# A change to a kernel

A Trainium2 kernel in raw Bass for eight cores. Each change is traced through the code before it is run; then its result is given, and at the end why.

## The inputs

From the reference program:

~~~python
D_MODEL = 2048
BATCH = 8
SEQ = 2048
DEPTH = 1
CHUNK = 64
SUB_CHUNK = 16
N_SUB = CHUNK // SUB_CHUNK
A_HEADS = 8
A_HEAD_DIM = 128
A_WIDTH = A_HEADS * A_HEAD_DIM
B_HEADS = 4
B_KEY_DIM = 128
B_VAL_DIM = 256
B_KEY_WIDTH = B_HEADS * B_KEY_DIM
B_VAL_WIDTH = B_HEADS * B_VAL_DIM
GK_RANK = 16
GATE_LOGIT_NORMALIZER = 16.0
IN_WIDTH = 4 * A_WIDTH + 2 * B_KEY_WIDTH + 2 * B_VAL_WIDTH + GK_RANK + 2 * D_MODEL
FFN_HIDDEN = -(-(8 * D_MODEL) // (3 * 256)) * 256
N_MOD = 6
EPS = 1e-6
kernel_name = "hgrn2_gla_parallel_hybrid_adaln"
def setup_inputs(seed: int = 0) -> dict:
    key = jax.random.key(seed)
    ks = jax.random.split(key, 20)
    D, L = D_MODEL, DEPTH
    def nrm(k, shape, s):
        return jax.random.normal(k, shape, jnp.float32) * s
    return {
        "x": nrm(ks[0], (BATCH, SEQ, D), 1.0),
        "c": nrm(ks[1], (BATCH, D), 1.0),
        "w_ada": nrm(ks[2], (L, D, N_MOD * D), 0.5 * D ** -0.5),
        "b_ada": nrm(ks[3], (L, N_MOD * D), 0.01),
        "norm1_w": 1.0 + nrm(ks[4], (L, D), 0.02),
        "w_in": nrm(ks[5], (L, D, IN_WIDTH), D ** -0.5),
        "w_gk2": nrm(ks[6], (L, GK_RANK, B_KEY_WIDTH), GK_RANK ** -0.5),
        "b_gk2": nrm(ks[7], (L, B_KEY_WIDTH), 0.01),
        "lb_param": nrm(ks[8], (L + 1, A_WIDTH), 0.5),
        "a_norm_w": 1.0 + nrm(ks[9], (L, A_HEAD_DIM), 0.02),
        "b_norm_w": 1.0 + nrm(ks[10], (L, B_VAL_DIM), 0.02),
        "w_up_a": nrm(ks[11], (L, A_WIDTH, D), A_WIDTH ** -0.5),
        "w_up_b": nrm(ks[12], (L, B_VAL_WIDTH, D), B_VAL_WIDTH ** -0.5),
        "w_o": nrm(ks[13], (L, D, D), D ** -0.5),
        "norm2_w": 1.0 + nrm(ks[14], (L, D), 0.02),
        "w_ffn_in": nrm(ks[15], (L, D, 2 * FFN_HIDDEN), D ** -0.5),
        "w_ffn_out": nrm(ks[16], (L, FFN_HIDDEN, D), FFN_HIDDEN ** -0.5),
        "final_norm_w": 1.0 + nrm(ks[17], (D,), 0.02),
    }
~~~

## The kernel

This version passes the check below. Parts that the changes do not touch are left out, as marked.

~~~python
import numpy as np
import concourse.bass as bass
import concourse.mybir as mybir
from concourse.bass_utils import run_bass_kernel_spmd
from contextlib import ExitStack
F32 = mybir.dt.float32
BF16 = mybir.dt.bfloat16
AF = mybir.ActivationFunctionType
ALU = mybir.AluOpType
D = 2048
T = 2048
ST = 1024
# ... lines 13 to 19 stand in the diff
SM_N2 = 112
SM_NF = 128
SM_LB0 = 144
SM_LB1 = 152
SM_ANW = 160
SM_BNW = 161
SM_BGK = 163
SM_C = 167
SM_LO = 183
NSM = 184
WOF = 16 * KB
HT = 44 * KB
MG = 76 * KB
Y = 108 * KB
Z = 140 * KB
class Count:
    def __init__(self, sem):
        self.sem, self.n, self.value = sem, 0, {}
    def up(self, *key):
        self.n += 1
        self.value[key] = self.n
        return self.sem, 1
    def landed(self, *key):
        self.n += 16
        self.value[key] = self.n
        return self.sem, 16
class Still:
    def matmul(self, *a, **k):
        return self
    transpose = activation = tensor_tensor = tensor_scalar = scalar_tensor_tensor = matmul
    tensor_copy = tensor_tensor_scan = memset = dma_start = then_inc = matmul
class Engine:
    def __init__(self, e):
        self.e, self.met = e or Still(), {}
        self.counting = e is None
    def wait_ge(self, count, *key):
        if self.counting:
            return
        v = count.value[key]
        if self.met.get(count, 0) < v:
            self.e.wait_ge(count.sem, v)
            self.met[count] = v
class Banks:
    def __init__(self, K):
        self.K, self.free = K, {}
    def take(self, pe, b, key, *free):
        if b in self.free:
            pe.wait_ge(*self.free[b])
        self.free[b] = free
        self.K.bank[key] = b
        return self.K.ps[b]
    def hold(self, b, *free):
        self.free[b] = free
class Plan:
    pass
def half(t, hf):
    return t[:, hf * 512:hf * 512 + 512]
def col(t, i):
    return t[:, i:i + 1]
def blocks(t, c):
    return t.rearrange("p (n t) -> p n t", t=c)
def mac(pe, p, pairs, first=True, last=True, again=False):
    ins = None
    for i, (w, r) in enumerate(pairs):
        ins = pe.e.matmul(p, w, r, start=first and i == 0, stop=last and i == len(pairs) - 1, skip_group_check=again)
    return ins
def chunk(w, k):
    return w[:, k * 128:k * 128 + 128]
def plan(nc, es):
    K = Plan()
    def din(name, shape):
        return nc.dram_tensor(name, list(shape), F32, kind="ExternalInput").ap()
    K.xT = din("xT", [16, 128, T])
    K.smalls_d = din("smalls", [128, NSM])
    K.c_d = din("c_row", [1, D])
    K.wgk2_d = din("wgk2", [128, 512])
    K.wgkl_d = din("wgkl", [128, 512])
    K.cst_d = din("cst", [128, 384])
    K.w_adc_d = din("w_ada_c", [32, 128, 2048])
    K.w_ada_d = din("w_ada_l", [64, 128, 2048])
    K.w_in_d = din("w_in_l", [56, 128, 2048])
    K.w_m_d = din("w_m_l", [16, 128, 4096])
    K.w_v_d = din("w_v_l", [16, 128, 2048])
    K.w_upa_d = din("w_upa_l", [16, 128, 1024])
    K.w_upb_d = din("w_upb_l", [16, 128, 1024])
    K.w_o_d = din("w_o_l", [8, 128, 2048])
    K.w_op_d = din("w_op_l", [4, 128, 4096])
    K.w_fi_d = din("w_fi_l", [44, 128, 4096])
    K.w_fp_d = din("w_fp_l", [3, 8, 128, 3072])
    K.w_fo_d = din("w_fo_l", [16, 128, 1024])
    K.outT = nc.dram_tensor("outT", [16, 128, T], F32, kind="ExternalOutput").ap()
    SB = es.enter_context(nc.sbuf_tensor("SB", [128, 207 * KB // 4], F32))
    PS = [es.enter_context(nc.psum_tensor(f"PS{i}", [128, 512], F32)) for i in range(8)]
    K.ps = [p[:, :] for p in PS]
    K.psb = [p[:, :].bitcast(BF16) for p in PS]
# ... lines 115 to 118 left out
    K.sb = sb
    at = [0]
# ... lines 121 to 124 left out
    K.cst = const(384, BF16)
    K.ident, K.m64, K.m128 = K.cst[:, 0:128], K.cst[:, 128:256], K.cst[:, 256:384]
    K.cm64, K.cm128 = const(512, BF16), const(512, BF16)
    K.onesA, K.onesB, K.onesD = const(128, BF16), const(128, BF16), const(128, F32)
    K.smalls = const(NSM, F32)
    at[0] = (at[0] + 511) // 512 * 512
    K.pers = [const(128, F32) for _ in range(8)] + [const(256, F32) for _ in range(4)]
    K.modr, K.mod = const(96, F32), const(96, F32)
    K.a1, K.a2, K.gt1h, K.bsc1 = [const(16, F32) for _ in range(4)]
    K.alpha, K.beta, K.nbeta, K.lbt = [const(8, F32) for _ in range(4)]
    K.nbgk = const(4, F32)
    K.ebl = [const(16, F32) for _ in range(3)]
    assert at[0] <= 15 * KB, at[0]
    K.slot = [sb(WOF + i * 4096, 2048, BF16) for i in range(6)]
    K.pair = [sb(WOF + i * 8192, 4096, BF16) for i in range(3)]
    K.hT = [sb(HT + 2 * KB * k, 1024, BF16) for k in range(16)]
    K.mg = [sb(MG + 2 * KB * k, 1024, BF16) for k in range(16)]
    K.yT = [sb(Y + 2 * KB * k, 1024, BF16) for k in range(16)]
    K.xres = [sb(Z + 4 * KB * k if k < 8 else Y + 4 * KB * (k - 8), 1024, F32) for k in range(16)]
    K.cond = sb(40 * KB, 2048, BF16)
    K.c_row = sb(MG + 24 * KB, 2048, F32, parts=1)
    K.onesr = sb(206 * KB, 128, F32, parts=1)
    K.ccol = sb(MG + 20 * KB, 16, BF16)
    K.adar = [sb(172 * KB + 4 * KB * i, 2048, BF16) for i in range(8)]
    K.xall = [sb(Y + 4 * KB * k, 1024, F32) for k in range(16)]
    K.rs0 = sb(MG, 1024, F32)
    K.q0 = [sb(MG + 4 * KB + 4 * KB * i, 1024, F32) for i in range(4)]
    K.eighth = [sb(WOF + 8 * KB + 2 * KB * i, 1024, BF16) for i in range(8)]
    K.part = {}
    for i, c in enumerate(EARLY):
        K.part[c] = sb((MG + 18 * KB + 4 * KB * i) if 0 < i < 3 else Y + 4 * KB * max(0, i - 2), 1024, F32)
    K.th = [sb(MG + 2 * KB * i, 512, F32) for i in range(2)]
    K.b = [sb(MG + 4 * KB + 2 * KB * i, 512, F32) for i in range(2)]
    K.eb = [sb(MG + 8 * KB + 2 * KB * i, 512, F32) for i in range(3)]
    K.enb = [sb(MG + 14 * KB + 2 * KB * i, 512, F32) for i in range(2)]
    K.sq = [sb(MG + 18 * KB + 2 * KB * i, 512, F32) for i in range(2)]
    K.wgk2 = sb(MG + 22 * KB, 512, F32)
    K.wgkl = sb(MG + 24 * KB, 512, BF16)
    K.wg = [sb(MG + 25 * KB, 512, BF16), sb(MG + 26 * KB, 512, BF16)]
    K.gkl = [sb(MG + 27 * KB, 512, BF16), sb(MG + 28 * KB, 512, BF16)]
    K.gkh = sb(MG + 29 * KB, 512, BF16)
    K.adax = [sb(MG + 22 * KB, 2048, BF16), sb(MG + 18 * KB, 2048, BF16)]
    K.yt = [sb(192 * KB, 512, F32), sb(MG + 30 * KB, 512, F32)]
    K.v = [sb(194 * KB, 4096, BF16), sb(Z + 10 * KB, 4096, BF16)]
    K.B0 = [sb(172 * KB + 2 * KB * i, 1024, BF16) for i in range(3)]
    K.B2 = [sb(178 * KB + 2 * KB * i, 1024, BF16) for i in range(3)]
    K.B5 = [sb(Z + 2 * KB * i, 1024, BF16) for i in range(3)]
    K.B1 = [sb(202 * KB + 2 * KB * i, 1024, BF16) for i in range(2)]
    K.B4 = [sb(184 * KB + 2 * KB * i, 1024, BF16) for i in range(4)]
    K.S = [sb(Z + 18 * KB + 2 * KB * i, 512, F32) for i in range(3)]
    K.Sbf = [sb(Z + 24 * KB + KB * i, 512, BF16) for i in range(4)]
    K.B7 = [sb(Z + 28 * KB + KB * i, 512, BF16) for i in range(2)]
    K.B8 = [sb(Z + 30 * KB + KB * i, 512, BF16) for i in range(2)]
    K.rs = [sb(Z + 6 * KB + 2 * KB * i, 512, F32) for i in range(2)]
    K.tha = [sb(172 * KB + 2 * KB * i, 512, F32) for i in range(2)]
    K.thb = [sb(176 * KB + 2 * KB * i, 512, F32) for i in range(4)]
    K.pa = [sb(184 * KB + 2 * KB * i, 512, F32) for i in range(4)]
    K.pb = [sb(192 * KB + 2 * KB * i, 512, F32) for i in range(2)]
    K.ms = [sb(196 * KB + 2 * KB * i, 1024, BF16) for i in range(4)]
    K.upw = [sb(Z + (24 + 2 * n) * KB, 1024, BF16) for n in range(4)]
    K.mnew = [sb(Z + KB * i, 512, BF16) for i in range(24)]
    K.accD = sb(HT, 1024, F32)
    K.rsD = sb(190 * KB, 1024, F32)
    K.dq = [sb(HT + 8 * KB + 2 * KB * i, 512, F32) for i in range(3)]
    K.dt = [sb(182 * KB + 2 * KB * i, 512, F32) for i in range(4)]
    K.os = [sb(194 * KB + 2 * KB * i, 1024, BF16) for i in range(4)]
    K.ot = [sb(o * KB, 512, F32) for o in (188, 190, 192, 74)]
    K.onew = [[sb(o + KB * i, 512, BF16) for i in range(8)] for o in (HT + 14 * KB, HT + 22 * KB, 172 * KB, 180 * KB)]
    K.wextra = [sb(o, 2048, BF16) for o in (202 * KB, HT + 4 * KB)]
    K.actT = [sb(172 * KB + 2 * KB * j, 1024, BF16) for j in range(12)]
    K.ft = [sb(196 * KB + 2 * KB * i, 512, F32) for i in range(4)]
# ... lines 196 to 229 left out
def late(s, c):
    return s == 0 and c in EARLY
RIGHTS = (8, 48, 4, 40)
def head_steps(s, positions=False):
# ... lines 234 to 269 left out
    def front_a(i):
# ... lines 271 to 286 left out
        for hf in range(2):
            event(at + 10 + 3 * hf, 'scan', n, hf)
            event(at + 23 + 2 * hf, 'b0', n, hf)
            event(at + 28 + 2 * hf, 'k1', n, hf)
            event(max(at + 32, pos[0]) + 5 + hf, 'b2', n, hf)
        block('g', n, 24 + i, 'sg')
    def front_b(i):
# ... lines 294 to 302 left out
        for hf in range(2):
            event(at + 26 + 8 * hf, 'bk', n, hf, 36 + i)
            event(at + 36 + 8 * hf, 'k1', n, hf)
        block('q', n, 32 + i, 'bq')
        block('g', n, 48 + 2 * i, 'sg')
        block('g2', n, 49 + 2 * i, 'sg2')
    vstart = 0
    for i in range(8):
        n = 12 * s + i
        if not (s == 0 and i == 1):
            front_a(i)
        if s == 0 and i == 0:
            front_a(1)
        if i % 4 == 0:
            vstart = values(4 * s + i // 4)
            base = max(base, vstart + 104)
        else:
            base = max(base, pos[0])
        tail(n, A, 12)
        base += 96
    piece(('gkl', s, 0), 4)
    event(pos[0], 'gc', s, 0)
    piece(('gkl', s, 1), 4)
    event(pos[0], 'gc', s, 1)
    for i in range(4):
        n = 12 * s + 8 + i
        if i % 2 == 0:
            vstart = values(4 * s + 2 + i // 2)
            base = max(base, vstart + 80)
        front_b(i)
        base = max(base, pos[0])
        tail(n, LAST_B, 16)
        base += 128
    if s == 0:
        for at in HEAD_ADAS:
            event(at, 'ada', 0)
    else:
        for i, x in enumerate(FINAL):
            event(20 + 5 * i if i < 16 else 10 * i - 60, 'final', *x)
    for i in range(4):
        event(base - 8 + RIGHTS[0] * i, 'rights', s, i)
        event(base + RIGHTS[1] + RIGHTS[2] * i, 'rights2', s, i)
    event(base + RIGHTS[3], 'mw', s)
    for fc in range(2):
        for row in range(2):
            for hf in range(2):
                piece(('m', s, fc, row, hf, 0), 8)
                piece(('m', s, fc, row, hf, 1), 8)
                event(pos[0], 'mt', s, fc, row, hf)
        for hf in range(2):
            piece(('ua', s, fc, hf), 8)
            event(pos[0], 'pa', s, fc, hf)
    for hf in range(2):
        piece(('ub', s, 0, hf), 8)
        event(pos[0], 'pb', s, 0, hf)
    out.sort()
    return [(pos, step) if positions else step for pos, _, _, step in out]
def side(n):
    return n % 12 < 8
def geometry(n):
    return (64, 128, 1, 8, 4) if side(n) else (128, 256, 2, 4, 2)
def vplace(n):
    s, i = divmod(n, 12)
    return (4 * s + i // 4, (i % 4) * 128) if i < 8 else (4 * s + 2 + (i - 8) // 2, (i % 2) * 256)
def state(K, n, c):
    gs, dv = geometry(n)[4], geometry(n)[1]
    return K.S[(4 * n + c // gs) % 3][:, (c % gs) * dv:(c % gs) * dv + dv]
def sbf(K, n, c):
    gs, dv = geometry(n)[4], geometry(n)[1]
# ... lines 372 to 377 stand in the diff
    for j in range(4):
        p = banks.take(pe, 4 + j, ('cond', j), K.act, 'cond', j)
        pe.e.matmul(p, K.onesr, K.c_row[:, j * 512:j * 512 + 512], start=True, stop=True).then_inc(*K.pe.up('cond', j))
    def modulation(n):
        w = K.adar[n % 8]
# ... lines 383 to 390 stand in the diff
        pe.wait_ge(K.act, 'square', k)
        for hf in range(2):
            if k == 0:
                pe.wait_ge(K.dve, 'ones')
                banks.take(pe, hf, ('norm', hf), K.act, 'rs0', hf)
            pe.e.matmul(K.ps[hf], K.onesD, half(K.q0[k % 4], hf), start=k == 0, stop=k == 15).then_inc(*K.pe.up('norm', k, hf))
    def first(kc):
        for j, c in enumerate((8, 0)):
            for hf in range(2):
                if kc == 0:
                    pe.wait_ge(K.d_slot[j], 'w', c)
                    banks.take(pe, 2 * j + hf, ('fq'[j], 0, hf), K.act, ('th', 'sq')[j], 0, hf)
                pe.wait_ge(K.act, 'hT', kc, hf)
                ins = pe.e.matmul(K.ps[2 * j + hf], chunk(K.slot[j], kc), half(K.hT[kc], hf), start=kc == 0, stop=kc == 15)
                if kc == 15:
                    ins.then_inc(*K.pe.up('fq'[j], 0, hf))
    done = [0]
# ... lines 408 to 415 stand in the diff
            p = banks.take(pe, 4 + done[0] % 3, ('early', m, hf), K.dve, 'early', m, hf)
            mac(pe, p, [(chunk(w, k - k0), half(K.hT[k], hf)) for k in range(k0, k1)]).then_inc(*K.pe.up('early', m, hf))
            done[0] += 1
    for kc in range(16):
        if kc:
            modulation(2 * kc)
# ... lines 422 to 430 stand in the diff
        ring[0] += 1
        return banks.take(pe, (ring[0] - 1) % 4, key, *free)
    tails = [0]
    def take_tail(key, *free):
        tails[0] += 1
        return banks.take(pe, 4 + (tails[0] - 1) % 4, key, *free)
    freed_by = {'f': 'th', 'q': 'sq', 'g': 'sg', 'g2': 'sg2'}
    if s == 0:
        pe.wait_ge(K.d_const[2], 'cst')
    for step in head_steps(s):
        kind = step[0]
        if kind in ('f', 'q', 'g', 'g2', 'k'):
            _, n, hf, c, part = step
            w = K.slot[K.w['w', s, c]]
            if part == 0:
                pe.wait_ge(K.d_slot[K.w['w', s, c]], 'w', s, c)
                if s == 1:
                    pe.wait_ge(K.act, 'next', 15, hf)
                if kind == 'k' or kind == 'q' and not side(n):
                    p = take((kind, n, hf), K.dve, 'b' + kind, n, hf)
                else:
                    p = take((kind, n, hf), K.act, freed_by[kind], n, hf)
            p = K.ps[K.bank[kind, n, hf]]
            ins = mac(pe, p, [(chunk(w, k), half(K.hT[k], hf)) for k in range(8 * part, 8 * part + 8)], part == 0, part == 1)
            if part:
                ins.then_inc(*K.pe.up(kind, n, hf))
        elif kind == 'late':
            _, name, n, hf, c = step
            w = K.slot[K.w['w', s, c]]
            pe.wait_ge(K.d_slot[K.w['w', s, c]], 'w', s, c)
            p = take((name, n, hf), K.dve, 'late', name, n, hf)
            mac(pe, p, [(chunk(w, k - E2), half(K.hT[k], hf)) for k in range(E2, 16)]).then_inc(*K.pe.up(name, n, hf))
        elif kind == 'v':
            _, gi, tb, part = step
            if part == 0:
                take(('v', gi, tb), K.dve, 'v', gi, tb)
            p = K.ps[K.bank['v', gi, tb]]
            for i in (2 * part, 2 * part + 1):
                slot = K.w['v', gi, i]
                pe.wait_ge(K.d_slot[slot], 'v', gi, i)
                ins = mac(pe, p, [(K.hT[4 * i + j][:, tb * 128:tb * 128 + 128], K.slot[slot][:, j * 512:j * 512 + 512])
                                  for j in range(4)], i == 0, i == 3)
                if i == 3 or tb == 7:
                    ins.then_inc(*K.pe.up('v', gi, tb, i))
        elif kind == 'gkl':
            hf = step[2]
            pe.wait_ge(K.d_const[4], 'wgkl', s)
            p = take((kind, s, hf), K.dve, 'gkl', s, hf)
            for k in range(16):
                ins = pe.e.matmul(p[32 * (k % 4):32 * (k % 4) + 32, :], K.wgkl[:, k * 32:k * 32 + 32], half(K.hT[k], hf),
                                  start=k < 4, stop=k >= 12, tile_position=(0, 32 * (k % 4)))
            ins.then_inc(*K.pe.up(kind, s, hf))
        elif kind == 'gp':
            _, n, hf = step
            i = n % 12 - 8
            p = take((kind, n, hf), K.act, 'gl', n, hf)
            pe.wait_ge(K.dve, 'gkl', s, hf)
            mac(pe, p, [(chunk(w, i), K.gkl[hf]) for w in K.wg]).then_inc(*K.pe.up(kind, n, hf))
        elif kind == 'T':
            n = step[1]
            take_tail((kind, n), K.act, 'B5', n)
            p = K.psb[K.bank[kind, n]]
            pe.wait_ge(K.dve, 'k1', n, 1)
            for b in range(8):
                ins = pe.e.transpose(chunk(p, b), chunk(K.B1[n % 2], b), K.ident)
            ins.then_inc(*K.pe.up(kind, n))
        elif kind == 'sc':
            _, n, hf = step
            p = take_tail((kind, n, hf), K.dve, 'B7', n, hf)
            pe.wait_ge(K.dve, 'b2', n, hf)
            for j in range(4):
                b = 4 * hf + j
                ins = pe.e.matmul(chunk(p, j), chunk(K.B0[n % 3], b), chunk(K.B2[n % 3], b), start=True, stop=True)
# ... lines 504 to 517 left out
        elif kind == 'o':
# ... lines 519 to 522 left out
            for ec in range(ne):
                p = take_tail((kind, n, hf, ec), K.dve, 'y', n, hf)
                pe.wait_ge(K.dve, 'state', n, hf)
                for j in range(4):
                    b = 4 * hf + j
                    pe.e.matmul(chunk(p, j), v[:, b * 512 + vcol + ec * 128:b * 512 + vcol + ec * 128 + 128],
                                chunk(K.B7[hf], j), start=True, stop=False)
                    for cc in range(128 // C):
                        c = (128 // C) * b + cc
                        ins = pe.e.matmul(p[:, j * 128 + cc * C:j * 128 + cc * C + C], chunk(sbf(K, n, c), ec),
# ... lines 533 to 535 left out
        elif kind == 'nm':
# ... lines 537 to 540 left out
            mac(pe, p, [(K.onesA if ne == 1 else K.onesB, K.B8[hf if ne == 1 else ec]) for ec in range(ne)]
# ... lines 542 to 551 left out
        if step in NORM3:
            hf = NORM3.index(step)
            tensor_norm(K, pe, banks, 6 + hf, K.acc3, hf, ('norm3', 0, hf), (K.dve, 'addo', 0, 15, hf, 'sum'),
                        (K.act, 'rs3', 0, hf))
def plain(K, pe, wp, row, acts, hf, p, part, key, made=None):
    hk = len(acts) // 2
    blk = ((3, 1), (2, 0))[row]
    if made:
        for i, k in enumerate(H2_ORDER[8 * part:8 * part + 8]):
            made(k)
            ins = mac(pe, p, [(chunk(wp, blk[k % 2] * hk + k // 2), half(acts[k], hf))], part == 0 and i == 0, part == 1 and i == 7)
        ins.then_inc(*K.pe.up(*key, *((part,) if part == 0 else ())))
        return
    for g in (2 * part, 2 * part + 1):
        mac(pe, p, [(chunk(wp, blk[k % 2] * hk + k // 2), half(acts[k], hf)) for k in range(4 * g, 4 * g + 4)],
            g == 0, g == 3).then_inc(*K.pe.up(*key, *((g,) if g < 3 else ())))
def tensor_up(K, pe, take, s, kind, fc, hf):
# ... lines 569 to 578 left out
    mac(pe, p, [(chunk(w, k), half(y[k], hf)) for k in range(8)]).then_inc(*K.pe.up(kind, s, fc, hf))
def seven(K, pe, wp, hk, rights, sums, take, key, empty, between=(None, None, None)):
# ... lines 581 to 583 left out
    def part(p, w, r, first, again):
        return mac(pe, p, [(chunk(w, k), r[k]) for k in range(hk)], first, True, again)
    a, b = [take((key, x), *empty[x]) for x in 'ab']
    part(a, a11, rights['11'], True, False).then_inc(*K.pe.up(key, 'a1'))
# ... lines 588 to 635 left out
def tensor_merge(K, pe, banks, s):
# ... lines 637 to 639 left out
    def take(key, *free):
        ring[0] += 1
        return banks.take(pe, order[(ring[0] - 1) % 16], key, *free)
# ... lines 643 to 646 left out
        def up(kind, c):
            for hf in range(2):
                tensor_up(K, pe, take, s, kind, c, hf)
# ... lines 650 to 655 left out
def six(pe, banks, start=0):
    ring = [start]
    def take(key, *free):
        ring[0] += 1
        return banks.take(pe, (ring[0] - 1) % 6, key, *free)
    return take
def tensor_norm(K, pe, banks, b, acc, hf, key, made, empty):
    p = banks.take(pe, b, key, *empty)
    pe.wait_ge(*made)
    pe.e.matmul(p, K.onesD, half(acc, hf), start=True, stop=True).then_inc(*K.pe.up(*key))
def tensor_proj(K, pe, banks, s):
    take = six(pe, banks)
    rights = proj_rights(K, s)
    def block(fc, hf, w, *landed, between=None):
        pe.wait_ge(*landed)
        p = take(('proj', s, fc, hf), K.dve, 'addx', s, fc, hf)
        pairs = [(chunk(w, k), half(K.mg[k], hf)) for k in range(16)]
        pe.wait_ge(K.dve, 'mg', s, 14, hf)
        mac(pe, p, pairs[:8], True, False)
        if between:
            between()
        mac(pe, p, pairs[8:15], False, False)
        pe.wait_ge(K.dve, 'mg', s, 15, hf)
        mac(pe, p, pairs[15:], False, True).then_inc(*K.pe.up('proj', s, fc, hf))
# ... lines 680 to 692 left out
    def norm():
        tensor_norm(K, pe, banks, 6, K.accD, 0, ('normD', s, 0), (K.dve, 'addx', s, 15, 0, 'sum'), (K.act, 'rsD', s, 0))
# ... lines 695 to 704 left out
def tensor_ffn(K, pe, banks, s):
    take = six(pe, banks)
# ... lines 707 to 709 left out
    for hf in range(2):
        def made(k):
            pe.wait_ge(K.act, 'h2', s, k, hf)
        for j in range(3):
# ... lines 714 to 718 left out
            if hf == 0 and j == 0:
                tensor_norm(K, pe, banks, 7, K.accD, 1, ('normD', s, 1), (K.dve, 'addx', s, 15, 1, 'sum'), (K.act, 'rsD', s, 1))
    last = None
    for q in range(4):
        rights = ffn_rights(K, s, q)
        for j in range(3 if q == 0 else 0, 12 if q < 3 else 8):
# ... lines 725 to 730 left out
            if s == 0 and q == 3 and j in (1, 2):
                tensor_norm(K, pe, banks, 5 + j, K.nrs, j - 1, ('normN', j - 1), (K.dve, 'nsq', 59 + 2 * j), (K.act, 'nrs', j - 1))
# ... lines 733 to 736 left out
    if s == 0:
        def out(fc, hf, w, *landed):
# ... lines 739 to 741 left out
            mac(pe, p, [(chunk(w, k), half(K.actT[k], hf)) for k in range(7)], True, False)
# ... lines 743 to 745 left out
            mac(pe, p, [(chunk(w, 7), half(K.actT[7], hf))], False, True).then_inc(*K.pe.up('out', s, fc, hf))
# ... lines 747 to 757 left out
    else:
        for n, (c0, width) in enumerate(LAST):
            for fc in range(16):
# ... lines 761 to 766 left out
                mac(pe, p, [(chunk(K.wq[fc], k), K.actT[k][:, c0:c0 + width]) for k in range(7)], True, False)
# ... lines 768 to 770 left out
                mac(pe, p, [(chunk(K.wq[fc], 7), K.actT[7][:, c0:c0 + width])], False, True).then_inc(*K.pe.up('last', fc, n))
                if n == 1 and fc == 1:
                    tensor_final0(K, pe, banks)
                if n and fc >= 2:
                    tensor_squares(K, pe, banks, n, fc - 2)
            if n:
                for fc in (14, 15):
                    tensor_squares(K, pe, banks, n, fc)
LAST = ((0, 512), (512, 256), (768, 128), (896, 128))
def tensor_final0(K, pe, banks):
    p = banks.take(pe, 6, ('norm3', 1, 0), K.act, 'rs3', 1, 0)
# ... lines 782 to 785 left out
def tensor_squares(K, pe, banks, n, fc):
    b, width = (0, 7, 6, 7)[n], LAST[n][1]
    if fc == 0:
        banks.take(pe, b, ('ends', n), K.act, 'rs3', 1, n)
# ... lines 790 to 792 left out
def tensor_out_pair(K, pe, take, s, q, i, r, before):
# ... lines 794 to 799 left out
    def part(p, w, right, first, again):
        return mac(pe, p, [(chunk(w, k), right[k]) for k in range(6)], first, True, again)
    a, b, c = take((key, 'a'), K.dve, key, 'x11'), take((key, 'b'), K.dve, key, 'x21'), take((key, 'c'), K.dve, key, 'x12')
    pe.wait_ge(K.dve, 'act', s, q, 10, 0)
    part(a, a11, r['11'], True, False).then_inc(*K.pe.up(key, 'a1'))
# ... lines 805 to 826 left out
def tensor(K, pe):
    banks = Banks(K)
    tensor_start(K, pe, banks)
    for s in range(NST):
        tensor_heads(K, pe, banks, s)
        tensor_merge(K, pe, banks, s)
        tensor_proj(K, pe, banks, s)
        tensor_ffn(K, pe, banks, s)
# ... lines 835 to 838 left out
def scalar_start(K, act):
    act.wait_ge(K.d_const[0], 'smalls')
    act.e.activation(out=K.ccol, in_=K.smalls[:, SM_C:SM_C + 16], func=AF.Silu).then_inc(*K.act.up('ccol'))
# ... lines 842 to 854 left out
    for kc in range(16):
        for hf in range(2):
            act.wait_ge(K.dve, 'xn', kc, hf)
            act.e.activation(out=half(K.hT[kc], hf), in_=half(K.xall[kc], hf), func=AF.Identity, bias=col(K.mod, kc),
                             scale=col(K.a1, kc)).then_inc(*K.act.up('hT', kc, hf))
# ... lines 860 to 870 left out
def scalar_heads(K, act, s):
# ... lines 872 to 878 left out
    for step in head_steps(s):
# ... lines 880 to 889 left out
        elif kind == 'ln':
            i = n % 12
            for hf in range(2):
                act.wait_ge(K.act, 'th', n, hf)
                act.wait_ge(K.dve, 'alpha')
                act.e.activation(out=K.b[hf], in_=K.th[hf], func=AF.Ln, bias=col(K.alpha, i),
                                 scale=col(K.beta, i)).then_inc(*K.act.up('b', n, hf))
        elif kind == 'gl':
            i = n % 12 - 8
            for hf in range(2):
                act.wait_ge(K.pe, 'gp', n, hf)
                act.e.activation(out=K.b[hf], in_=K.ps[K.bank['gp', n, hf]], func=AF.Exp, bias=col(K.nbgk, i),
# ... lines 902 to 976 left out
def scalar_seven(K, act, key, t, *reused):
    act.wait_ge(K.pe, key, 'a1')
# ... lines 979 to 1034 left out
def scalar_h2(K, act, s, fc, hf):
    act.wait_ge(K.dve, 'h2', s, fc, hf)
    act.wait_ge(K.dve, 'mod', 48 + fc)
    act.e.activation(out=half(K.mg[fc], hf), in_=K.dt[H2_ORDER.index(fc) % 4], func=AF.Identity, bias=col(K.mod, 48 + fc),
                     scale=col(K.a2, fc)).then_inc(*K.act.up('h2', s, fc, hf))
# ... lines 1040 to 1054 left out
def scalar_ffn(K, act, s):
# ... lines 1056 to 1070 left out
    for key in ffn_jobs(s):
        name, _, q, j = key
        if name == 'out':
            act.wait_ge(K.pe, key, 'a1')
# ... lines 1075 to 1078 left out
        def next_square(i):
# ... lines 1080 to 1086 left out
            if k == 0:
                act.wait_ge(K.dve, 'mod', 95)
# ... lines 1089 to 1100 left out
    if s == 0:
# ... lines 1102 to 1108 left out
        def hidden(k):
            for hf in range(2):
                act.wait_ge(K.dve, 'nh', k, hf)
                act.wait_ge(K.pe, ('ffn', 0, 3, 7), 'b4')
                act.e.activation(out=half(K.hT[k], hf), in_=half(K.nh[k % 5], hf), func=AF.Identity, bias=col(K.mod, k),
                                 scale=col(K.a1, k)).then_inc(*K.act.up('next', k, hf))
        hidden(0)
        hidden(1)
        for fc in range(10):
            for hf in range(2):
                square(fc, hf)
            hidden(fc + 2)
        for fc in range(6):
            square(10 + fc, 0)
            if fc < 4:
                hidden(12 + fc)
        for fc in range(6):
            square(10 + fc, 1)
    else:
        for n, (c0, width) in enumerate(LAST):
            for fc in range(16):
                x = K.xres[fc][:, c0:c0 + width]
                act.wait_ge(K.dve, 'addl', fc, n)
                if n == 0:
                    if fc >= 6:
                        act.wait_ge(K.dve, 'acc', fc - 4)
                    out = half((K.acc3, K.acc4)[fc], 0) if fc < 2 else K.ft[fc % 4]
                else:
                    if 16 * n + fc - 4 >= 16:
                        act.wait_ge(K.pe, 'lsq', (fc - 4) % 16, n - (fc < 4))
                    else:
                        act.wait_ge(K.dve, 'acc', 12 + fc)
                    out = K.ft[(16 * n + fc) % 4][:, 0:width]
                act.e.activation(out=out, in_=x, func=AF.Square).then_inc(*K.act.up('lsq', fc, n))
                act.wait_ge(K.act, 'lsq', fc, n)
                act.e.activation(out=x, in_=x, func=AF.Copy, scale=col(K.smalls, SM_NF + fc)).then_inc(*K.act.up('scaled', fc, n))
                if n == 1 and fc == 2:
                    act.wait_ge(K.pe, 'norm3', 1, 0)
                    table_ln_exp(act, K, half(K.rs3, 0), K.ps[6], ('rs3', 1, 0))
            if n:
                act.wait_ge(K.pe, 'lsq', 15, n)
                table_ln_exp(act, K, K.rs3[:, c0:c0 + width], K.ps[K.bank['ends', n]][:, 0:width], ('rs3', 1, n))
OUT = [(fc, hf) for fc in range(10) for hf in range(2)] + [(10 + i, hf) for hf in range(2) for i in range(6)]
def scalar(K, act):
    scalar_start(K, act)
    for s in range(NST):
        scalar_heads(K, act, s)
        scalar_merge(K, act, s)
        scalar_proj(K, act, s)
        scalar_ffn(K, act, s)
def vector_start(K, dve):
    dve.e.memset(K.onesr, 1.0).then_inc(*K.dve.up('onesr'))
    dve.e.memset(K.onesD, 1.0 / D).then_inc(*K.dve.up('ones'))
    dve.wait_ge(K.d_const[0], 'smalls')
    sm = K.smalls
    dve.e.tensor_tensor(out=K.lbt, in0=sm[:, SM_LB0:SM_LB0 + 8], in1=sm[:, SM_LB1:SM_LB1 + 8],
                        op=ALU.subtract).then_inc(*K.dve.up('lbt'))
    dve.e.tensor_scalar(out=K.nbgk, in0=sm[:, SM_BGK:SM_BGK + 4], scalar1=-1.0, scalar2=None, op0=ALU.mult, op1=ALU.bypass)
    dve.e.tensor_scalar(out=K.bsc1, in0=sm[:, SM_BADA + 16:SM_BADA + 32], scalar1=1.0, scalar2=None, op0=ALU.add,
                        op1=ALU.bypass).then_inc(*K.dve.up('bsc1'))
    dve.e.memset(K.onesA, 1.0 / 128)
    dve.e.memset(K.onesB, 1.0 / 256)
    for t in K.pers:
        ins = dve.e.memset(t, 0.0)
    for t, c in ((K.cm64, 64), (K.cm128, 128)):
        dve.e.memset(t, 1.0).then_inc(*K.dve.up('mask', c))
        dve.wait_ge(K.dve, 'mask', c)
        dve.e.memset(blocks(t, c)[:, :, 0:1], 0.0).then_inc(*K.dve.up('mask made', c))
    dve.wait_ge(K.act, 'lbt')
    for t, m, a in ((K.alpha, 0.25, 0.75), (K.beta, -0.25, 0.25), (K.nbeta, 0.25, -0.25)):
        dve.e.tensor_scalar(out=t, in0=K.lbt, scalar1=m, scalar2=a, op0=ALU.mult, op1=ALU.add).then_inc(*K.dve.up('alpha'))
    done = [0]
    def early(count):
        for _ in range(count):
            m, hf = divmod(done[0], 2)
            stage, i = divmod(m, 10)
# ... lines 1185 to 1191 stand in the diff
            done[0] += 1
    dve.wait_ge(K.dve, 'bsc1')
    for kc in range(16):
        dve.wait_ge(K.pe, 'adc', 2 * kc)
        dve.e.tensor_scalar(out=col(K.a1, kc), in0=K.ps[7][:, 0:1], scalar1=col(K.bsc1, kc), scalar2=col(sm, SM_N1 + kc),
                            op0=ALU.add, op1=ALU.mult).then_inc(*K.dve.up('adc', 2 * kc))
        for hf in range(2):
            dve.wait_ge(K.act, 'rs0', hf)
# ... lines 1200 to 1213 stand in the diff
        dve.wait_ge(K.act, 'cond', 3)
    dve.e.scalar_tensor_tensor(out=w, in0=w, scalar=1.0, in1=K.cond, op0=ALU.mult, op1=ALU.mult,
                               accum_out=col(K.modr, m)).then_inc(*K.dve.up('modr', m))
    dve.wait_ge(K.dve, 'modr', m)
    dve.e.tensor_tensor(out=col(K.mod, m), in0=col(K.modr, m), in1=col(K.smalls, SM_BADA + m),
                        op=ALU.add).then_inc(*K.dve.up('mod col', m))
    if m // 16 == 2:
        dve.wait_ge(K.dve, 'mod col', m)
        dve.e.tensor_scalar(out=col(K.gt1h, m - 32), in0=col(K.mod, m), scalar1=0.5, scalar2=None, op0=ALU.mult,
                            op1=ALU.bypass).then_inc(*K.dve.up('mod', m))
    elif m // 16 == 4:
        dve.wait_ge(K.dve, 'mod col', m)
        dve.e.tensor_scalar(out=col(K.a2, m - 64), in0=col(K.mod, m), scalar1=1.0, scalar2=col(K.smalls, SM_N2 + m - 64),
                            op0=ALU.add, op1=ALU.mult).then_inc(*K.dve.up('mod', m))
    else:
        K.dve.value['mod', m] = K.dve.n
HEAD_ADAS = (330, 418, 439, 514, 535, 610, 631, 706, 727, 802, 823, 898, 919, 946, 994, 1042, 1090, 1138, 1186, 1234, 1282, 1330, 1378, 1426, 1474)
HEAD_B = 715
AGKL = 32 + max(i for i, at in enumerate(HEAD_ADAS) if i % 2 and at < HEAD_B)
ADA = list(range(32, 48)) + list(range(64, 80)) + list(range(48, 64)) + list(range(80, 96))
def vector_heads(K, dve, s):
    last = 12 * s + 11
    adas = [0]
    def decayed(n, hf, C):
        nb = 512 // C
        b0, b1, eb = half(K.B0[n % 3], hf), half(K.B1[n % 2], hf), eb_tile(K, n, hf)
        end = blocks(eb, C)[:, :, C - 1:C]
        dve.wait_ge(K.dve, 'B0', n, hf)
        dve.wait_ge(K.act, 'eb', n, hf)
        if n % 12 > 1:
            dve.wait_ge(K.pe, 'T', n - 2)
        dve.e.tensor_tensor(out=blocks(b1, C), in0=blocks(b0, C), in1=end.broadcast_to([128, nb, C]),
                            op=ALU.mult).then_inc(*K.dve.up('k1', n, hf))
        dve.e.tensor_copy(out=K.ebl[n % 3][:, hf * nb:hf * nb + nb].rearrange("p (n o) -> p n o", o=1),
                          in_=end).then_inc(*K.dve.up('ebl', n, hf))
    for step in head_steps(s):
        kind, n = step[0], step[1]
        if kind == 'ladd':
            _, name, n, hf, c = step
            part = half(K.part[c], hf)
            dve.wait_ge(K.pe, name, n, hf)
            dve.e.tensor_tensor(out=part, in0=K.ps[K.bank[name, n, hf]], in1=part, op=ALU.add).then_inc(*K.dve.up('late', name, n, hf))
        elif kind == 'scan':
            _, n, hf = step
            dve.wait_ge(K.act, 'b', n, hf)
            dve.e.tensor_tensor_scan(out=K.b[hf], data0=K.cm64 if side(n) else K.cm128, data1=K.b[hf], initial=0.0,
                                     op0=ALU.mult, op1=ALU.add).then_inc(*K.dve.up('scan', n, hf))
        elif kind == 'b0':
            _, n, hf = step
            dve.wait_ge(K.act, 'enb', n, hf)
            if n % 12 > 2:
                dve.wait_ge(K.pe, 'sc', n - 3, 1)
            dve.e.scalar_tensor_tensor(out=half(K.B0[n % 3], hf), in0=K.th[hf], scalar=1.0, in1=K.enb[hf],
                                       op0=ALU.subtract, op1=ALU.mult).then_inc(*K.dve.up('B0', n, hf))
        elif kind == 'k1':
            decayed(n, step[2], geometry(n)[0])
        elif kind == 'b2':
            _, n, hf = step
            dve.wait_ge(K.act, 'sq', n, hf)
            dve.wait_ge(K.act, 'eb', n, hf)
            if n % 12 > 2:
                dve.wait_ge(K.pe, 'o', n - 3, 1, geometry(n - 3)[2] - 1)
            dve.e.scalar_tensor_tensor(out=half(K.B2[n % 3], hf), in0=K.sq[hf], scalar=col(K.nbeta, n % 12),
                                       in1=eb_tile(K, n, hf), op0=ALU.mult, op1=ALU.mult).then_inc(*K.dve.up('b2', n, hf))
        elif kind == 'bk':
            _, n, hf, c = step
            if late(s, c):
                src = half(K.part[c], hf)
# ... lines 1282 to 1308 left out
        elif kind == 'gc':
# ... lines 1310 to 1321 left out
            dve.e.scalar_tensor_tensor(out=K.gkl[hf], in0=K.gkh, scalar=col(K.smalls, SM_LO), in1=p, op0=ALU.mult,
# ... lines 1323 to 1342 left out
        elif kind == 'st':
            _, n, c = step
            C, dv, ne, nch, gs = geometry(n)
            hf, k = divmod(c, nch)
# ... lines 1347 to 1354 left out
            dve.e.scalar_tensor_tensor(out=to, in0=state(K, n, c), scalar=col(K.ebl[n % 3], c), in1=kv, op0=ALU.mult,
# ... lines 1356 to 1358 left out
        elif kind == 'yt':
# ... lines 1360 to 1362 left out
            for ec in range(ne):
# ... lines 1364 to 1368 left out
                dve.e.scalar_tensor_tensor(out=yt, in0=K.ps[K.bank['o', n, hf, ec]], scalar=col(K.smalls, nw),
# ... lines 1370 to 1521 left out
def vector_proj(K, dve, s):
# ... lines 1523 to 1534 left out
    def add(fc, hf, src, *made):
# ... lines 1536 to 1538 left out
        dve.wait_ge(K.dve, 'mod', 32 + fc)
        dve.e.scalar_tensor_tensor(out=x, in0=src, scalar=col(K.gt1h, fc), in1=x, op0=ALU.mult,
# ... lines 1541 to 1626 left out
def vector_ffn(K, dve, s):
# ... lines 1628 to 1758 left out
    if s == 0:
        def add(fc, hf):
# ... lines 1761 to 1763 left out
            dve.e.scalar_tensor_tensor(out=x, in0=K.ps[K.bank['out', s, fc, hf]], scalar=col(K.mod, 80 + fc), in1=x,
# ... lines 1765 to 1796 left out
    else:
        def last_add(fc, n):
# ... lines 1799 to 1802 left out
            dve.e.scalar_tensor_tensor(out=x, in0=K.ps[K.bank['last', fc, n]][:, 0:width], scalar=col(K.mod, 80 + fc), in1=x,
# ... lines 1804 to 1836 left out
def final_scale(K, dve, fc, hf):
# ... lines 1838 to 1840 left out
    dve.e.scalar_tensor_tensor(out=x, in0=x, scalar=col(K.smalls, SM_NF + fc), in1=half(K.rs3, hf), op0=ALU.mult,
                               op1=ALU.mult).then_inc(*K.dve.up('final', 0, fc, hf))
def vector_out_pair(K, dve, s, q, i, weights):
    key = ('out', s, q, i)
    x11, x12, x21, x22 = [half(K.xres[2 * i + r], hf) for r in range(2) for hf in range(2)]
    g1, g2 = col(K.mod, 80 + 2 * i), col(K.mod, 81 + 2 * i)
# ... lines 1847 to 1850 left out
    dve.wait_ge(K.dve, 'mod', 95)
# ... lines 1852 to 1864 left out
        for k in range(6):
            right_op(K, dve, r['t4'][k], r['21'][k], r['t2'][k], ALU.subtract, 'ot4', s, q)
        dve.wait_ge(K.dve, key, 'x22')
        add(x22, b, g2, 'b3', 'x22 last')
        weights('s2')
    add(x11, a, g1, 'a2', 'x11')
    weights('s4')
    dve.wait_ge(K.dve, key, 'x12 first')
    add(x12, c, g1, 'd', 'x12')
    weights('a21')
    if i:
        dve.wait_ge(K.dve, key, 'x22')
        add(x22, b, g2, 'b3', 'x22 last')
    if i == 7:
        r = ffn_rights(K, s, q + 1)
        for k in range(8):
            right_op(K, dve, r['t3'][k], r['t2'][k], r['11'][k], ALU.subtract, 't3', 'ffn', s, q + 1)
        for k in range(2):
            right_op(K, dve, r['t4'][k], r['21'][k], r['t2'][k], ALU.subtract, 't4', 'ffn', s, q + 1)
    add(x21, b, g2, 'b4', 'x21')
    if i == 7:
        for k in range(2, 8):
            right_op(K, dve, r['t4'][k], r['21'][k], r['t2'][k], ALU.subtract, 't4', 'ffn', s, q + 1)
def vector(K, dve):
    vector_start(K, dve)
    for s in range(NST):
        vector_heads(K, dve, s)
        vector_merge(K, dve, s)
        vector_proj(K, dve, s)
        vector_ffn(K, dve, s)
def head_loads(s):
    first, end, out = {}, {}, []
    adas = [-1, 60]
    for pos, step in head_steps(s, True):
        if step[0] in ('f', 'q', 'g', 'g2', 'k'):
            key = ('w', s, step[3])
        elif step[0] == 'late':
            key = ('w', s, step[4])
        elif step[0] == 'v':
            key = ('v', step[1])
        elif step[0] == 'ada':
            adas.append(pos)
            continue
        else:
            continue
        first.setdefault(key, pos)
        end[key] = pos
    ring = [0, 1, 4, 2, 3] if s == 0 else [0, 1, 2, 3, 4, 5]
    last, m = {}, 0
    for key in first:
        for i in range(4 if key[0] == 'v' else 1):
            slot = ring[m % len(ring)]
            m += 1
            out.append((last.get(slot, -2 if s == 0 and m > 5 else -3), len(out), key + ((i,) if key[0] == 'v' else ()), slot))
            last[slot] = end[key]
    for i, at in enumerate(adas[:-2]):
        if i % 2 and HEAD_ADAS[i] > HEAD_B:
            at = max(at, 790)
        out.append((at + 25, len(out), ('ada', ADA[i]), i))
    out.append((100 if s else HEAD_ADAS[AGKL - 32] + 25, len(out), ('wgkl', s), None))
    p = 1 if s else 0
    out.append((max(last[2 * p], last[2 * p + 1]), len(out), ('m', s), None))
    out.sort()
    return out
def gpsimd_start(K, pool):
    def modulation(n):
        m = 16 * (1 - n % 2) + n // 2
        if n >= 8:
            pool.wait_ge(K.pe, 'adc', n - 8)
# ... lines 1934 to 1940 stand in the diff
                         ).then_inc(*K.d_eighth[m % 8].landed('early', m))
    modulation(0)
    for m in range(8):
        early(m)
    pool.wait_ge(K.d_x[8], 0)
    modulation(1)
    pool.wait_ge(K.d_x[11], 0)
    modulation(2)
    pool.wait_ge(K.d_x[13], 0)
# ... lines 1950 to 1969 stand in the diff
    K.free[slot] = free
    K.w[key] = slot
def fill_pair(K, pool, place, src, key, free, cols=4096):
    pool.wait_ge(*K.free[2 * place])
    pool.wait_ge(*K.free[2 * place + 1])
    pool.e.dma_start(out=K.pair[place][:, 0:cols], in_=src).then_inc(*K.d_slot[2 * place].landed(*key))
    K.free[2 * place] = K.free[2 * place + 1] = free
    K.w[key] = place
def block_end(s, c):
    if c < 32:
        return 'qfxg'[c // 8], 12 * s + c % 8, 1
    if c < 40:
        return 'qk'[(c - 32) // 4], 12 * s + 8 + c % 4, 1
    return ('g', 'g2')[c % 2], 12 * s + 8 + (c - 48) // 2, 1
def gpsimd_heads(K, pool, s):
    last = 12 * s + 11
    for _, _, key, slot in head_loads(s):
        if key[0] == 'w':
            c = key[2]
            if late(s, c):
                fill(K, pool, slot, K.slot[slot][:, 0:2048 - E2 * 128], K.w_in_d[c, :, E2 * 128:2048], key, (K.pe, *block_end(s, c)))
            else:
                fill(K, pool, slot, K.slot[slot], K.w_in_d[c], key, (K.pe, *block_end(s, c)))
        elif key[0] == 'v':
            fill(K, pool, slot, K.slot[slot], K.w_v_d[key[1] % 4 * 4 + key[2]], key, (K.pe, 'v', key[1], 7, key[2]))
        elif key[0] == 'ada':
            m, late_b = key[1], HEAD_ADAS[slot] > HEAD_B
            if slot % 2 == 0:
                fill(K, pool, 5, K.slot[5], K.w_ada_d[m - 32], key, (K.dve, 'modr', m))
                continue
            if slot > 1 and HEAD_ADAS[slot - 2] > HEAD_B:
                pool.wait_ge(K.dve, 'modr', ADA[slot - 2])
            elif late_b:
                pool.wait_ge(K.dve, 'b2', 7, 1)
            elif slot > 1:
                pool.wait_ge(K.dve, 'modr', ADA[slot - 2])
            else:
                pool.wait_ge(K.act, 'th', 1, 1)
                pool.wait_ge(K.act, 'sq', 1, 1)
            pool.e.dma_start(out=K.adax[late_b], in_=K.w_ada_d[m - 32]).then_inc(*K.d_adax[late_b].landed(*key))
        elif key[0] == 'm':
            fill_pair(K, pool, 1 if s else 0, K.w_m_d[0], ('m', s, 0), (K.pe, 'm', s, 0, 1, 1))
        else:
            if s == 0:
                pool.wait_ge(K.dve, 'modr', AGKL)
            else:
                pool.wait_ge(K.pe, 'norm3', 0, 1)
            pool.e.dma_start(out=K.wgkl, in_=K.wgkl_d[:, :]).then_inc(*K.d_const[4].landed('wgkl', s))
    for fc in range(2):
        slot = (4 if s else 2) + fc
        fill(K, pool, slot, K.slot[slot][:, 0:1024], K.w_upa_d[fc], ('ua', s, fc), (K.pe, 'ua', s, fc, 1))
        K.w['ua', s, fc] = ('slot', slot)
    fill_pair(K, pool, 0 if s else 2, K.w_m_d[1], ('m', s, 1), (K.pe, 'm', s, 1, 1, 1))
    fill_merge(K, pool, s, 2)
    K.upfree = {0: (K.pe, 'o', last, 1, 1), 1: (K.pe, 'o', last, 1, 1), 2: (K.pe, 'o', last, 1, 1), 3: (K.pe, 'nm', last, 1)}
    for fc in range(2):
        fill_up(K, pool, s, 'ub', fc)
def fill_up(K, pool, s, kind, fc):
    n = fc % 2 + (2 if kind == 'ub' else 0)
    pool.wait_ge(*K.upfree[n])
    src = K.w_upa_d if kind == 'ua' else K.w_upb_d
    pool.e.dma_start(out=K.upw[n], in_=src[fc]).then_inc(*K.d_up[n].landed(kind, s, fc))
    K.upfree[n] = (K.pe, kind, s, fc, 1)
    K.w[kind, s, fc] = ('up', n)
def fill_merge(K, pool, s, fc):
    place = 2 * (fc % 2) if s == 0 else (fc - 1) % 3
    fill_pair(K, pool, place, K.w_m_d[fc], ('m', s, fc), (K.pe, ('merge', s, fc), 'b4'))
def gpsimd_merge(K, pool, s):
    def ada(i):
# ... lines 2039 to 2238 left out
def prep_inputs(x, c, w_ada, b_ada, norm1_w, w_in, w_gk2, b_gk2, lb_param, a_norm_w, b_norm_w,
# ... lines 2240 to 2269 left out
    sm = np.zeros((128, NSM), np.float32)
    sm[:, SM_BADA:SM_BADA + 96] = _pcol(f(b_ada)[0])
    sm[:, SM_N1:SM_N1 + 16] = _pcol(f(norm1_w)[0])
    sm[:, SM_N2:SM_N2 + 16] = _pcol(f(norm2_w)[0])
    sm[:, SM_NF:SM_NF + 16] = _pcol(f(final_norm_w))
    sm[:, SM_LB0:SM_LB0 + 8] = _pcol(f(lb_param)[0])
    sm[:, SM_LB1:SM_LB1 + 8] = _pcol(f(lb_param)[1])
    sm[:, SM_ANW:SM_ANW + 1] = _pcol(f(a_norm_w)[0])
    sm[:, SM_BNW:SM_BNW + 2] = _pcol(f(b_norm_w)[0])
    sm[:, SM_BGK:SM_BGK + 4] = _pcol(f(b_gk2)[0])
    sm[:, SM_LO] = -((np.arange(128) // 16) % 2)
    sms = []
    for b in range(8):
        sms.append(sm.copy())
# ... lines 2284 to 2303 left out
~~~

## The check

Each version is built for the chip and then run in the instruction-level simulator with its race detector on. The run must end, and the outputs must be finite and agree with the reference within bounds. A version can fail by a data race, a semaphore race, a deadlock, NaN or inf, wrong values, a read of memory that it has not written, or a refusal by the build. The simulator fills memory that was never written with NaN and refuses most reads of bytes that still belong to an earlier tile.

## Change 1, to the kernel above

~~~diff
--- before.py
+++ after.py
@@ -13,7 +13,8 @@
 NST = T // ST
 EPS = 1e-6
 KB = 1024
-E1, E2 = 8, 13
+E = 0, 4, 9, 13
+E2 = E[3]
 EARLY = (24, 9, 1, 10, 2, 11, 36, 37, 38, 39)
 SM_BADA = 0
 SM_N1 = 96
@@ -372,6 +373,8 @@
     return K.Sbf[c // gs][:, (c % gs) * dv:(c % gs) * dv + dv]
 NORM3 = ('f', 12, 0, 8, 1), ('f', 12, 1, 8, 1)
 FINAL = [(fc, hf) for fc in (0, 1, 2, 7, 6, 4, 5, 3, *range(8, 16)) for hf in range(2)]
+def early_count(kc):
+    return 0 if kc < 4 else 4
 def tensor_start(K, pe, banks):
     pe.wait_ge(K.d_const[1], 'c_row')
     pe.wait_ge(K.dve, 'onesr')
@@ -383,8 +386,11 @@
         pe.wait_ge(K.d_ada[n % 8], n)
         if n == 0:
             pe.wait_ge(K.act, 'ccol')
-        p = banks.take(pe, 7, ('adc', n), K.dve, 'adc', n)
-        mac(pe, p[:, 0:1], [(chunk(w, k), col(K.ccol, k)) for k in range(16)]).then_inc(*K.pe.up('adc', n))
+        if n > 1:
+            pe.wait_ge(K.dve, 'adc', n - 2)
+        p = K.ps[7]
+        banks.hold(7, K.dve, 'adc', n)
+        mac(pe, p[:, n % 2:n % 2 + 1], [(chunk(w, k), col(K.ccol, k)) for k in range(16)]).then_inc(*K.pe.up('adc', n))
     for k in range(16):
         if k == 2:
             modulation(0)
@@ -408,8 +414,7 @@
     def early(count):
         for _ in range(count):
             m, hf = divmod(done[0], 2)
-            stage, i = divmod(m, 10)
-            k0, k1 = ((0, E1), (E1, E2))[stage]
+            k0, k1 = E[m // 10:m // 10 + 2]
             w = K.eighth[m % 8]
             pe.wait_ge(K.d_eighth[m % 8], 'early', m)
             pe.wait_ge(K.act, 'hT', k1 - 1, hf)
@@ -422,9 +427,9 @@
         modulation(2 * kc + 1)
         if kc:
             first(kc - 1)
-        early(0 if kc < 8 else 2 if kc == 8 else 3)
+        early(early_count(kc))
     first(15)
-    early(40 - done[0])
+    early(60 - done[0])
 def tensor_heads(K, pe, banks, s):
     ring = [0]
     def take(key, *free):
@@ -1185,7 +1190,7 @@
             part, p = half(K.part[EARLY[i]], hf), K.ps[4 + done[0] % 3]
             dve.wait_ge(K.pe, 'early', m, hf)
             if stage:
-                dve.wait_ge(K.dve, 'early', i, hf)
+                dve.wait_ge(K.dve, 'early', m - 10, hf)
                 dve.e.tensor_tensor(out=part, in0=p, in1=part, op=ALU.add).then_inc(*K.dve.up('early', m, hf))
             else:
                 dve.e.tensor_copy(out=part, in_=p).then_inc(*K.dve.up('early', m, hf))
@@ -1200,14 +1205,14 @@
             x = half(K.xall[kc], hf)
             if hf == 1:
                 dve.wait_ge(K.pe, 'adc', 2 * kc + 1)
-                dve.e.tensor_tensor(out=col(K.mod, kc), in0=K.ps[7][:, 0:1], in1=col(sm, SM_BADA + kc),
+                dve.e.tensor_tensor(out=col(K.mod, kc), in0=K.ps[7][:, 1:2], in1=col(sm, SM_BADA + kc),
                                     op=ALU.add).then_inc(*K.dve.up('adc', 2 * kc + 1))
             ins = dve.e.tensor_tensor(out=x, in0=x, in1=half(K.rs0, hf), op=ALU.mult)
             ins.then_inc(*K.dve.up('xn made', kc, hf))
         for hf in range(2):
             K.dve.value['xn', kc, hf] = K.dve.n
-        early(0 if kc < 8 else 2 if kc == 8 else 3)
-    early(40 - done[0])
+        early(early_count(kc))
+    early(60 - done[0])
 def modulate(K, dve, m, w, *landed):
     dve.wait_ge(*landed)
     if m == 32:
@@ -1934,7 +1939,7 @@
         pool.e.dma_start(out=K.adar[n % 8], in_=K.w_adc_d[m]).then_inc(*K.d_ada[n % 8].landed(n))
     def early(m):
         stage, i = divmod(m, 10)
-        k0, k1 = ((0, E1), (E1, E2))[stage]
+        k0, k1 = E[stage:stage + 2]
         if m >= 8:
             pool.wait_ge(K.pe, 'early', m - 8, 1)
         pool.e.dma_start(out=K.eighth[m % 8][:, 0:(k1 - k0) * 128], in_=K.w_in_d[EARLY[i], :, k0 * 128:k1 * 128]
@@ -1950,20 +1955,20 @@
     pool.e.dma_start(out=K.slot[0], in_=K.w_in_d[8]).then_inc(*K.d_slot[0].landed('w', 8))
     modulation(3)
     pool.e.dma_start(out=K.slot[1], in_=K.w_in_d[0]).then_inc(*K.d_slot[1].landed('w', 0))
-    for n in range(4, 24):
+    for n in range(4, 16):
         modulation(n)
     at = 8
-    for n in range(24, 32, 2):
-        for m in {24: (8,), 26: (9,), 28: (10, 11), 30: (12,)}[n]:
+    for n in range(16, 32, 2):
+        modulation(n)
+        for m in range(at, at + 2):
             early(m)
-            at = m + 1
-        modulation(n)
+        at += 2
         modulation(n + 1)
     pool.e.dma_start(out=K.cst, in_=K.cst_d[:, :]).then_inc(*K.d_const[2].landed('cst'))
-    for m in range(at, 20):
+    for m in range(at, 30):
         early(m)
-    K.free = {0: (K.pe, 'f', 0, 1), 1: (K.pe, 'q', 0, 1), 2: (K.pe, 'early', 17, 1), 3: (K.pe, 'early', 19, 1),
-              4: (K.pe, 'early', 13, 1), 5: (K.pe, 'early', 15, 1)}
+    K.free = {0: (K.pe, 'f', 0, 1), 1: (K.pe, 'q', 0, 1), 2: (K.pe, 'early', 25, 1), 3: (K.pe, 'early', 27, 1),
+              4: (K.pe, 'early', 29, 1), 5: (K.pe, 'early', 23, 1)}
 def fill(K, pool, slot, t, src, key, free):
     pool.wait_ge(*K.free[slot])
     pool.e.dma_start(out=t, in_=src).then_inc(*K.d_slot[slot].landed(*key))
~~~

### Trace

1. The diff, in order.
- `E = 0, 4, 9, 13`, `E2 = E[3]`: the early products go from two k-ranges to three. E2 stays 13.
- `early_count(kc)`: 0 for kc below 4, then 4 per trip, used by PE and DVE.
- `modulation(n)` on PE: `banks.take` of bank 7 becomes an explicit wait on DVE `'adc', n - 2`, plus `banks.hold`. The output column becomes `n % 2`.
- `early` on PE: k0 and k1 come from E, and the total is 60.
- `early` on DVE: the accumulate waits on key `m - 10`.
- DVE reads column 1 of `K.ps[7]` for odd n.
- Pool `early`: the same ranges. The load order is redone, the range ends at 30, and `K.free` names new keys.

2. Ranges and buffer size. Stages cover k 0..3, 4..8 and 9..12, so 4, 5 and 4 chunks. An `eighth` tile has 1024 columns and at most 640 are used. The late part still starts at E2 = 13, so all 16 chunks are summed once. `m // 10` gives 0, 1, 2 for m up to 29, and `E[stage:stage + 2]` always has two entries.

3. DVE accumulate key. For m = 10 the key is `('early', 0, hf)`; for m = 20 it is `('early', 10, hf)`, the previous stage of the same part. The old key i would have named stage 0 only, so the change follows the chain. First-stage copies write `part` before any add reads it.

4. Do the earlier first-stage copies overwrite live `xall`? `K.part` for i = 0 sits on xall[0], and i = 3..9 on xall[1..7]. PE's stage-0 wait covers only hT 3. At kc = 7, m = 6 and 7 write xall[4] and xall[5]. PE runs `first(6)` before that, with `pe.wait_ge(K.act, 'hT', kc, hf)` for kc = 6, both halves. ACT produces hT in kc order, so xall[4] and xall[5] have been read. At kc = 8, m = 8 and 9 write xall[6] and xall[7] after `first(7)`. At kc = 4, 5 and 6 the tiles are xall[0] to xall[3], after `first(3)` or later. Closed by that hT wait inside `first`. Parts 1 and 2 lie at MG+22 KB to MG+30 KB, clear of q0 (to MG+20 KB). They cross c_row, whose PE reads come earlier in PE's in-order matmuls.

5. Can Pool and PE deadlock? Pool at n = 16 issues modulation 16 (needs adc 8), then early 8 and 9, which need early 0 and 1. PE does those at kc = 4, needing modulations 8 and 9, already issued. At n = 24, early 16 and 17 need early 8 and 9, done at kc = 8 with modulations 16 and 17 and eighths 8 and 9, all issued. At n = 30, early 22 and 23 need 14 and 15, done at kc = 11 with modulations 22 and 23, issued. After the loop `at` is 24, and early 24..29 need 16..21. PE by kc = 15 has done 48 halves, m up to 23, and the tail does 12 more. No cycle appears. At kc = 9, m = 10 waits for hT 8, which `first(8)` already needed. The last stage at kc = 14 waits for hT 12, also done.

6. DVE and PE in the early banks. Four halves use banks 4..6 by `done % 3`, so the fourth waits for DVE to free the first. DVE's `early(kc)` follows its kc work, which needs adc 2kc + 1, issued on PE before `early(kc)`. Progress holds.

7. `K.free`. Slot 2 holds eighths 0 and 1, last used by m = 24 and 25; slot 3 holds 2 and 3 (26, 27); slot 4 holds 4 and 5 (28, 29); slot 5 holds 6 and 7 (22, 23). The keys 25, 27, 29, 23 are right. Each `d_eighth` load m waits for PE early m - 8, which waited for the earlier load, so increments on one semaphore do not mix.

8. Bank 7, steady state. Formerly `take` made matmul n wait for DVE adc n - 1. Now `if n > 1: pe.wait_ge(K.dve, 'adc', n - 2)`. Take kc = 4. PE issues modulation(8), then directly modulation(9), which waits for `d_ada[1]` and DVE adc 7. DVE, on PE adc 8, runs `tensor_scalar` with in0 `K.ps[7][:, 0:1]`. Does anything put that read before modulation(9)'s 16 matmuls into `p[:, 1:2]`? The weights for n = 9 waited on PE adc 1, which is no DVE event. PE's only DVE condition here is adc 7. So DVE reads column 0 and PE writes column 1 of the same 2 KiB bank on all 128 partitions, with no order.

9. Is a disjoint column enough? The Trainium skill's PSUM page says two engines on the same bank and 32-partition quadrant collide even at disjoint columns, with colliding reads mostly wrong, and that semaphores must guard by bank. The bytes differ, and `start=True` clears only bits, so column 0's data survives in values; the fault is the unordered bank access. The pattern recurs through n = 31.

10. Bank 7, first trip. `take(pe, 7, ...)` for n = 0 used to wait on `free[7]`, which cond set to ACT `'cond', 3`. That wait is gone: n = 0 waits only for `d_ada[0]` and `'ccol'`. PE has passed ACT `'square', 1` by then. Whether ACT copies cond 3 before that square lies in lines left out, so this stays open. If it comes later, modulation(0) overwrites column 0 under ACT's read.

11. Weighing. Loads, ranges, aliases and keys close. What remains is bank 7, where PE's write n and DVE's read n - 1 are unordered for odd n, from n = 1 on, and for even n from 2 to 8, and possibly ACT's cond read. The forecast is a PSUM bank conflict reported as a race; the doubt is whether the check treats disjoint columns as one bank.

Verdict before the run: it fails with a data race (chance of passing: 23 in 100).

### Result

The version failed with a data race.

~~~text
PsumBankConflict: PSUM bank conflict (core 0): PE WRITE(PS7) and the earlier DVE READ(PS7) both use PSUM bank 7, partitions 0-31, and nothing orders them: the earlier instruction is DVE instruction #27 and engine PE is only synchronized with DVE instructions through #3.
Prior Instruction I-24086 : DVE TensorScalarPtr out=[dt.float32@SB_set+3392:[[52992, 128], [1, 1]]] in=[dt.float32@PS7_set:[[512, 128], [1, 1]], dt.float32@SB_set+3440:[[52992, 128], [1, 1]], dt.float32@SB_set+1056:[[52992, 128], [1, 1]]] op0=AluOpType.add reverse0=False op1=AluOpType.mult reverse1=False apply_transpose=False is_tensor_scalar_addr=False is_scalar_tensor_tensor=False is_tensor_tensor_scan=False negate_second_output=False  update:S[vector_done]++1
Current Instruction I-1491 :  PE Matmult out=[dt.float32@PS7_set+1:[[512, 128], [1, 1]]] in=[dt.bfloat16@SB_set+49152:[[105984, 128], [1, 1]], dt.bfloat16@SB_set+90112:[[105984, 128], [1, 128]]] start_tensor_calc=True stop_tensor_calc=False tile_size=(128, 128) tile_position=(0, 0) 
~~~

## Trying a fix

Step 8 found it: instruction #27 is DVE's `tensor_scalar` on column 0 of PS7, the PE Matmult writes `PS7_set+1`, and PE knows DVE only through #3. Even products must wait for both previous reads, and DVE for both products. Step 10's lost cond wait returns too.

~~~diff
--- before.py
+++ after.py
@@ -387,8 +387,7 @@
         if n == 0:
             pe.wait_ge(K.act, 'ccol')
-        if n > 1:
-            pe.wait_ge(K.dve, 'adc', n - 2)
+        if n % 2 == 0:
+            banks.take(pe, 7, ('adc', n), K.dve, 'adc', n + 1)
         p = K.ps[7]
-        banks.hold(7, K.dve, 'adc', n)
         mac(pe, p[:, n % 2:n % 2 + 1], [(chunk(w, k), col(K.ccol, k)) for k in range(16)]).then_inc(*K.pe.up('adc', n))
     for k in range(16):
@@ -1198,5 +1197,5 @@
     dve.wait_ge(K.dve, 'bsc1')
     for kc in range(16):
-        dve.wait_ge(K.pe, 'adc', 2 * kc)
+        dve.wait_ge(K.pe, 'adc', 2 * kc + 1)
         dve.e.tensor_scalar(out=col(K.a1, kc), in0=K.ps[7][:, 0:1], scalar1=col(K.bsc1, kc), scalar2=col(sm, SM_N1 + kc),
                             op0=ALU.add, op1=ALU.mult).then_inc(*K.dve.up('adc', 2 * kc))
~~~

PE writes both columns, DVE then reads both, and the next even product waits for DVE's odd read, so no PS7 accesses of the two engines overlap. The first take again waits for ACT cond 3. DVE now needs the odd product sooner, but that product needs only its load and the preceding pair's reads, so no cycle appears. A hidden fault in the three-stage loads and their aliases is the main risk. Chance of passing: 80 in 100.

The patched version passed the check.

The run confirms the pairing on bank 7, not on a chip, and the unchanged early loads and aliases. It cures the fault: the odd product still skips a DVE read, but DVE's first read of a pair no longer overlaps the odd product. "That product needs only its load and the preceding pair's reads" is false: PE runs in order, so product 1 also follows the norm sums, and later ones the preceding `first` and `early` matmuls.

## Why change 1 failed

The deciding rule is in the Trainium skill's PSUM page: PSUM is guarded by bank and quadrant, and TensorE writes against VectorE reads at disjoint columns raised `PSUM_COLLISION`. Before the change, `banks.take(pe, 7, ('adc', n), K.dve, 'adc', n)` made each product wait for DVE's read of the one before. A chip could be harmed whenever the accesses overlap; not run there.

The trace in hindsight. The forecast was right. Steps 8 and 9 decided it, and both hold. The result settles step 11's doubt, since the checker counts disjoint columns as one bank.

Step 4's place for parts 1 and 2 stands on recount: by `MG + 18 * KB + 4 * KB * i` with i = 1 and 2, they start at MG+22 KB and end at MG+30 KB. Recounted likewise: 640 of 1024 columns, 48 halves by kc = 15, 12 after.

Step 10 rested on left-out lines, and its ACT doubt stays unsettled for the failing version. In the patched version n = 0 goes through `take` again, so it waits for ACT `'cond', 3`.

To carry over. When a change makes a PSUM double buffer out of columns and relaxes the wait by one turn, check that the two halves are in different banks or quadrants, or that waits still order the two engines' accesses, as in the patch.
